# A change to a kernel

A Trainium2 kernel in Tile. Each change is traced through the code before it is run; then its result is given, and at the end why.

## The inputs

From the reference program:

~~~python
D_MODEL = 2048
BATCH = 1
SEQ = 256
DEPTH = 1
MIX_WIDTH = D_MODEL
POOL_WIDTH = MIX_WIDTH // 2
POOL_WINDOWS = (2, 4, 8, 16)
POOL_GROUP = POOL_WIDTH // len(POOL_WINDOWS)
ATTN_WIDTH = MIX_WIDTH - POOL_WIDTH
HEAD_DIM = 128
N_HEADS = ATTN_WIDTH // HEAD_DIM
DILATED_PATTERNS = ((128, 1), (512, 4), (2048, 16))
MAX_WINDOW = max(w for w, _ in DILATED_PATTERNS)
Q_BLOCK = 128
IN_WIDTH = POOL_WIDTH + 3 * ATTN_WIDTH
D_FF = 4 * D_MODEL
NORM_EPS = 1e-6
N_MEM = 256
D_MIX = D_MODEL
D_DELTA = D_MIX // 2
D_CONV = D_MIX - D_DELTA
DN_HEADS = 8
DN_HEAD_DIM = D_DELTA // DN_HEADS
DN_CONV_W = 4
DN_CHUNK = 64
CF_CONV_W = 31
XA_HEADS = 4
XA_HEAD_DIM = D_MODEL // XA_HEADS
D_FF_2 = 4 * D_MODEL
EPS = 1e-6
D_IN = 4 * D_DELTA + 2 * DN_HEADS + 2 * D_CONV
_drawn_inputs = setup_inputs
def setup_inputs(seed=0):
    out = dict(first_inputs(seed))
    for name, value in second_inputs(seed + 1).items():
        if name != "x":
            out[name + "_2"] = value
    return out
def setup_inputs(seed=0):
    import zlib
    import numpy as np
    out = dict(_drawn_inputs(seed))
    spreads = {}
    factors = {'norm_mix_g_2': 3.596,
     'dn_norm_g_2': 8.0,
     'cf_dw_b_2': 3.221,
     'cf_ln_g_2': 20.3,
     'cf_ln_b_2': 23.556,
     'norm_xa_g_2': 8.0,
     'norm_mem_g_2': 8.0,
     'norm_mlp_g_2': 12.62,
     'norm_final_g_2': 22.649}
    for name, (base, spread) in spreads.items():
        noise = np.random.default_rng([zlib.crc32(name.encode()), seed]).standard_normal(out[name].shape)
        drawn = base * np.exp(spread * noise) if base else spread * noise
        out[name] = __import__('jax').numpy.asarray(drawn.astype(out[name].dtype))
    for name, factor in factors.items():
        out[name] = (out[name] * factor).astype(out[name].dtype)
    return out
~~~

## The kernel

This version passes the check below.

~~~python
import math
from contextlib import ExitStack
import numpy as np
import concourse.bacc as bacc
import concourse.bass as bass
import concourse.tile as tile
from concourse import mybir
from concourse.bass_utils import run_bass_kernel_spmd
F32 = mybir.dt.float32
F32R = mybir.dt.float32r
I32 = mybir.dt.int32
AF = mybir.ActivationFunctionType
ALU = mybir.AluOpType
AX = mybir.AxisListType
D = 2048
T = 256
KT = D // 128
EPS = 1e-6
HEADS = 8
WINDOWS = (2, 4, 8, 16)
PATTERNS = ((128, 1), (512, 4), (2048, 16))
SLOPES = [2.0 ** (-8.0 * (h + 1) / HEADS) for h in range(HEADS)]
NEG = -1.0e30
NT = 14
RSQRT_SEED = 0x5F3759DF
VEC_COLS = [
    ("g_mix", 16), ("pool_scale", 8), ("g_pool", 8), ("g_attn", 8), ("g_mlp", 16),
    ("g_fin", 16), ("g_mix2", 16), ("g_dn", 1), ("cf_b", 8), ("ln_g", 8), ("ln_b", 8),
    ("g_xa", 16), ("g_mem", 16), ("g_mlp2", 16), ("g_fin2", 16),
    ("dn_w", 96), ("cf_w", 248), ("a_log", 8), ("dt_bias", 8),
]
VEC_OFF = {}
_o = 0
for _n, _w in VEC_COLS:
    VEC_OFF[_n] = (_o, _w)
    _o += _w
NVEC = _o
CON_COLS = [
    ("ident", 128), ("dist", 384), ("logc", 384), ("tri", 128), ("mid", 128),
    ("after", 128), ("causal", 128), ("winv", 16),
]
CON_OFF = {}
_o = 0
for _n, _w in CON_COLS:
    CON_OFF[_n] = (_o, _w)
    _o += _w
NCON = _o
def shape_constants():
    p = np.arange(128)
    c = np.zeros((128, NCON), np.float32)
    def put(name, v):
        o, w = CON_OFF[name]
        c[:, o:o + w] = v
    put("ident", np.eye(128))
    d0 = p[:, None] - p[None, :]
    d1 = 128 + p[:, None] - np.arange(256)[None, :]
    d = np.concatenate([d0, d1], axis=1)
    cnt = sum(((d >= 0) & (d <= w) & (d % s == 0)).astype(int) for w, s in PATTERNS)
    put("dist", np.where(cnt > 0, d, 0))
    put("logc", np.where(cnt > 0, np.log(np.maximum(cnt, 1)), NEG))
    s, t = p[:, None], p[None, :]
    put("tri", s <= t)
    put("mid", ((s >= 64) & (s <= t)).astype(int) - ((s < 64) & (s > t)).astype(int))
    put("after", s > t)
    put("causal", np.where(s <= t, 0.0, NEG))
    put("winv", np.broadcast_to(1.0 / (np.arange(16) + 1.0), (128, 16)))
    return c
def build(ctx, tc, a):
    nc = tc.nc
    PSUM = bass.MemoryType.PSUM
    cp = ctx.enter_context(tc.tile_pool(name="cp", bufs=1))
    wp = ctx.enter_context(tc.tile_pool(name="wp", bufs=3))
    p2 = ctx.enter_context(tc.tile_pool(name="p2", bufs=50))
    tp = ctx.enter_context(tc.tile_pool(name="tp", bufs=3))
    mm = ctx.enter_context(tc.tile_pool(name="mm", bufs=4, space=PSUM))
    sm = ctx.enter_context(tc.tile_pool(name="sm", bufs=4, space=PSUM))
    dp = ctx.enter_context(tc.tile_pool(name="dp", bufs=1, space=bass.MemoryType.DRAM))
    X = cp.tile([128, KT, T], F32, name="X")
    vec = cp.tile([128, NVEC], F32, name="vec")
    con = cp.tile([128, NCON], F32, name="con")
    ones = cp.tile([128, 1], F32, name="ones")
    avg = cp.tile([128, 128], F32, name="avg")
    def V(name, i=None, n=1):
        o, w = VEC_OFF[name]
        if i is None:
            return vec[:, o:o + w]
        return vec[:, o + i:o + i + n]
    def C(name):
        o, w = CON_OFF[name]
        return con[:, o:o + w]
    ident = C("ident")
    def big(dt=F32, name="b"):
        return p2.tile([128, 512], dt, name=name, tag="p2")
    class Packed:
        def __init__(self, n, name):
            self.t = [big(F32, name) for _ in range((n + 1) // 2)]
        def __getitem__(self, i):
            return self.t[i // 2][:, (i % 2) * 256:(i % 2) * 256 + 256]
    def tmp(name="t", w=256, dt=F32):
        return tp.tile([128, w], dt, name=name, tag="t", bufs=NT)
    def long(name):
        return tp.tile([128, 256], F32, name=name, tag="long", bufs=8)
    def tiny(w, tag="y", bufs=8):
        return tp.tile([128, w], F32, name=tag, tag=f"{tag}{w}", bufs=bufs)
    def psum(name="ps"):
        return sm.tile([128, 512], F32, name=name, tag="sm")
    def mul(out, x, y, eng=None):
        (eng or nc.vector).tensor_mul(out, x, y)
    def add(out, x, y, eng=None):
        (eng or nc.vector).tensor_add(out, x, y)
    def stt(out, x, s, y, op0, op1):
        nc.vector.scalar_tensor_tensor(out=out, in0=x, scalar=s, in1=y, op0=op0, op1=op1)
    def wload(src):
        raw = wp.tile([128, 1024], F32, name="raw", tag="raw", bufs=5)
        nc.sync.dma_start(out=raw, in_=src)
        hi = wp.tile([128, 1024], F32R, name="wH", tag="wH", bufs=3)
        nc.scalar.copy(hi, raw)
        lo = wp.tile([128, 1024], F32R, name="wL", tag="wL", bufs=3)
        nc.vector.tensor_sub(lo, raw, hi.bitcast(F32))
        return hi, lo
    def split(src, scale=None, name="a"):
        t = big(F32R, name)
        if scale is None:
            nc.scalar.copy(t[:, :256], src)
            nc.vector.tensor_sub(t[:, 256:], src, t[:, :256].bitcast(F32))
        else:
            nc.scalar.activation(t[:, :256], src, AF.Copy, scale=scale)
            stt(t[:, 256:], src, scale, t[:, :256].bitcast(F32), ALU.mult, ALU.subtract)
        return t
    def halves(ps, p=128):
        c = tmp("c")
        nc.scalar.copy(c[:p], ps[:p, 256:])
        s = tmp("s")
        add(s[:p], ps[:p, :256], c[:p])
        return s
    class Queue:
        def __init__(self, width):
            self.width, self.todo, self.active = width, [], []
        def put(self, task):
            self.todo.append(task)
        def step(self):
            while self.todo and len(self.active) < self.width:
                if self.todo[0] is None:
                    if self.active:
                        break
                    self.todo.pop(0)
                    continue
                self.active.append(self.todo.pop(0))
            for g in list(self.active):
                if next(g, STOP) is STOP:
                    self.active.remove(g)
        def drain(self):
            while self.todo or self.active:
                self.step()
    STOP = object()
    queues = []
    def pump():
        for q in queues:
            q.step()
    def gemm_f(W, groups, at, evac):
        nkg = len(at) // 8
        for group in groups:
            ps = {f: mm.tile([128, 512], F32, name="mm", tag="mm") for f in group}
            for kg in range(nkg):
                for f in group:
                    hi, lo = wload(W(f, kg))
                    for k in range(8):
                        x = at[kg * 8 + k]
                        first = kg == 0 and k == 0
                        last = kg == nkg - 1 and k == 7
                        w = slice(k * 128, k * 128 + 128)
                        nc.tensor.matmul(ps[f], lhsT=hi[:, w], rhs=x, start=first, stop=False)
                        nc.tensor.matmul(ps[f][:, :256], lhsT=lo[:, w], rhs=x[:, :256],
                                         start=False, stop=last)
            for f in group:
                evac(f, ps[f])
                pump()
    def gemm_t(W, ns, at, evac):
        for n in ns:
            ps = [mm.tile([128, 512], F32, name="mt", tag="mm") for _ in range(2)]
            for kg in range(8):
                hi, lo = wload(W(n, kg))
                for k in range(2):
                    x = at[kg * 2 + k]
                    first = kg == 0 and k == 0
                    last = kg == 7 and k == 1
                    w = slice(k * 512, k * 512 + 512)
                    for t in range(2):
                        xh = x[:, t * 128:t * 128 + 128]
                        xl = x[:, 256 + t * 128:256 + t * 128 + 128]
                        nc.tensor.matmul(ps[t], lhsT=xh, rhs=hi[:, w], start=first, stop=False)
                        nc.tensor.matmul(ps[t], lhsT=xh, rhs=lo[:, w], start=False, stop=False)
                        nc.tensor.matmul(ps[t], lhsT=xl, rhs=hi[:, w], start=False, stop=last)
                if kg % 2 == 1 and kg < 7:
                    pump()
            for t in range(2):
                evac(n, t, ps[t])
            pump()
    def rsqrt(v, w):
        r = tiny(w, "r")
        ri = r.bitcast(I32)
        nc.vector.tensor_scalar(out=ri, in0=v.bitcast(I32), scalar1=1, scalar2=None,
                                op0=ALU.logical_shift_right)
        nc.vector.tensor_scalar(out=ri, in0=ri, scalar1=-1, scalar2=RSQRT_SEED,
                                op0=ALU.mult, op1=ALU.add)
        h = tiny(w, "h")
        nc.vector.tensor_scalar(out=h, in0=v, scalar1=-0.5, scalar2=None, op0=ALU.mult)
        t = tiny(w, "t")
        for _ in range(3):
            mul(t, r, r)
            mul(t, t, h)
            stt(r, t, 1.5, r, ALU.add, ALU.mult)
        return r
    class Stat:
        def __init__(self):
            self.acc = long("acc")
            self.n = 0
        def add_sq(self, src, scale=1.0):
            if self.n == 0:
                nc.scalar.activation(self.acc, src, AF.Square, scale=scale)
            else:
                q = tmp("sq")
                nc.scalar.activation(q, src, AF.Square, scale=scale)
                add(self.acc, self.acc, q, nc.gpsimd)
            self.n += 1
        def mean(self, n, eps=EPS):
            ps = psum()
            for t in range(2):
                nc.tensor.matmul(ps[:, t:t + 1], lhsT=self.acc[:, t * 128:t * 128 + 128], rhs=ones,
                                 start=True, stop=True)
            v = tiny(2, "v")
            nc.vector.tensor_scalar(out=v, in0=ps[:, :2], scalar1=1.0 / n, scalar2=eps,
                                    op0=ALU.mult, op1=ALU.add)
            return v
        def rstd(self, n):
            return rsqrt(self.mean(n), 2)
    def bcast(r):
        ps = psum()
        for t in range(2):
            nc.tensor.matmul(ps[:, t * 128:t * 128 + 128], lhsT=r[:, t:t + 1].to_broadcast([128, 128]),
                             rhs=ident, start=True, stop=True)
        b = long("rb")
        nc.scalar.copy(b, ps[:, :256])
        return b
    nc.sync.dma_start(out=vec, in_=a["vec"])
    for i in range(4):
        nc.scalar.dma_start(out=X[:, 4 * i:4 * i + 4, :], in_=a["xT"][:, 4 * i:4 * i + 4, :])
    nc.gpsimd.dma_start(out=con, in_=a["con"])
    nc.vector.memset(ones, 1.0)
    nc.vector.memset(avg, 1.0 / 1024.0)
    def in_stage(k, gcol, stat):
        t = split(X[:, k, :], gcol)
        stat.add_sq(X[:, k, :])
        return t
    st = Stat()
    at = [in_stage(k, V("g_mix", k), st) for k in range(KT)]
    r1 = st.rstd(D)
    r1b = bcast(r1)
    pw = [big(F32, "pw") for _ in range(4)]
    for g in range(4):
        nc.gpsimd.dma_start(out=pw[g], in_=a["pool_w"][:, g, :])
    stp = Stat()
    yp = Packed(8, "yp")
    dcur = []
    def evac_u(f, ps):
        s = halves(ps)
        u = big(F32, "u")
        nc.gpsimd.memset(u[:, :16], 0.0)
        mul(u[:, 16:272], s, r1b)
        cur = u
        g = f // 2
        for j in range(g + 1):
            sh = 1 << j
            nxt = big(F32, "us")
            lo = 2 * sh - 1
            add(nxt[:, lo:272], cur[:, lo:272], cur[:, lo - sh:272 - sh], nc.gpsimd)
            cur = nxt
        w = WINDOWS[g]
        d = tmp("d")
        stt(d, cur[:, 16:272], 1.0 / w, u[:, 16:272], ALU.mult, ALU.subtract)
        e = tiny(16, "e", 3)
        mul(e[:, :w], cur[:, 16:16 + w], C("winv")[:, :w])
        nc.vector.tensor_sub(d[:, :w], e[:, :w], u[:, 16:16 + w])
        dcur.append(d)
        if f % 2 == 1:
            for o in range(2):
                po = psum()
                for c in range(2):
                    nc.tensor.matmul(po[:, :256], lhsT=pw[g][:, c * 256 + o * 128:c * 256 + o * 128 + 128],
                                     rhs=dcur[c], start=c == 0, stop=c == 1)
                i = g * 2 + o
                nc.scalar.activation(yp[i], po[:, :256], AF.Copy, scale=V("pool_scale", i))
                stp.add_sq(yp[i])
            dcur.clear()
    gemm_f(lambda f, kg: a["w_in_f"][f, kg], [[f] for f in range(8)], at, evac_u)
    vt = [[None, None], [None, None]]
    def evac_v(n, t, ps):
        vt[t][n] = big(F32, "v")
        nc.scalar.activation(vt[t][n], ps, AF.Copy, scale=r1[:, t:t + 1])
    gemm_t(lambda n, kg: a["w_in_t"][n, kg], range(2), at, evac_v)
    ymix = [None] * 16
    def norm_out(raw, gname, st, base):
        rb = bcast(st.rstd(1024))
        for i in range(8):
            y = tmp("t")
            stt(y, raw[i], V(gname, i), rb, ALU.mult, ALU.mult)
            ymix[base + i] = split(y)
    norm_out(yp, "g_pool", stp, 0)
    qk = {}
    ya = Packed(8, "ya")
    sta = Stat()
    attn_q = Queue(2)
    queues.append(attn_q)
    def attention(h):
        q, k = qk[h][:, :256], qk[h][:, 256:]
        t = big(F32, "at")[:, :384]
        stt(t, C("dist"), -SLOPES[h], C("logc"), ALU.mult, ALU.add)
        ps = psum()
        nc.tensor.matmul(ps[:, :128], lhsT=q[:, :128], rhs=k[:, :128], start=True, stop=True)
        nc.tensor.matmul(ps[:, 128:384], lhsT=q[:, 128:], rhs=k, start=True, stop=True)
        stt(t, ps[:, :384], 128.0 ** -0.5, t, ALU.mult, ALU.add)
        m = tiny(2, "m")
        nc.vector.reduce_max(m[:, 0:1], t[:, :128], axis=AX.X)
        nc.vector.reduce_max(m[:, 1:2], t[:, 128:], axis=AX.X)
        nm = tiny(2, "nm")
        nc.vector.tensor_scalar(out=nm, in0=m, scalar1=-1.0, scalar2=None, op0=ALU.mult)
        p = big(F32, "ap")[:, :384]
        l = tiny(2, "l")
        nc.scalar.activation(p[:, :128], t[:, :128], AF.Exp, bias=nm[:, 0:1], accum_out=l[:, 0:1])
        nc.scalar.activation(p[:, 128:], t[:, 128:], AF.Exp, bias=nm[:, 1:2], accum_out=l[:, 1:2])
        nc.vector.reciprocal(l, l)
        nc.scalar.activation(p[:, :128], p[:, :128], AF.Copy, scale=l[:, 0:1])
        nc.scalar.activation(p[:, 128:], p[:, 128:], AF.Copy, scale=l[:, 1:2])
        yield
        pt = psum()
        for j in range(3):
            nc.tensor.transpose(pt[:, j * 128:j * 128 + 128], p[:, j * 128:j * 128 + 128], ident)
        pts = big(F32, "apt")[:, :384]
        nc.vector.tensor_copy(pts, pt[:, :384])
        yield
        c = slice((h % 4) * 128, (h % 4) * 128 + 128)
        po = psum()
        nc.tensor.matmul(po[:, :256], lhsT=vt[0][h // 4][:, c], rhs=pts[:, :256], start=True, stop=False)
        nc.tensor.matmul(po[:, 128:256], lhsT=vt[1][h // 4][:, c], rhs=pts[:, 256:], start=False, stop=True)
        nc.scalar.copy(ya[h], po[:, :256])
        sta.add_sq(ya[h])
    def evac_qk(f, ps):
        h, is_k = f % 8, f >= 16
        s = halves(ps)
        if not is_k:
            qk[h] = big(F32, "qk")
        o = 256 if is_k else 0
        mul(qk[h][:, o:o + 256], s, r1b)
        if is_k:
            attn_q.put(attention(h))
    order = [[f] for h in range(8) for f in (8 + h, 16 + h)]
    gemm_f(lambda f, kg: a["w_in_f"][f, kg], order, at, evac_qk)
    attn_q.drain()
    norm_out(ya, "g_attn", sta, 8)
    SPLIT4 = [[0, 1, 2, 3]] + [[f] for f in range(4, 16)]
    ALLF = [[f] for f in range(16)]
    def residual(gain, rb=None, after=None):
        st = Stat()
        nxt = [None] * KT
        def evac(f, ps):
            s = halves(ps)
            if rb is not None:
                mul(s, s, rb)
            add(X[:, f, :], X[:, f, :], s)
            if gain is not None:
                nxt[f] = split(X[:, f, :], gain(f))
            st.add_sq(X[:, f, :])
            if after is not None:
                after(f)
        return evac, nxt, st
    ev, at, st = residual(lambda f: V("g_mlp", f))
    gemm_f(lambda f, kg: a["w_out_f"][f, kg], SPLIT4, ymix, ev)
    def mlp(w1, w2, at, st, gain, after=None):
        r = st.rstd(D)
        rr = tiny(2, "rr")
        mul(rr, r, r)
        rb = bcast(rr)
        for half in range(2):
            hid = []
            def evac_up(f, ps):
                s = halves(ps)
                q = tmp("t")
                stt(q, s, 0.0, s, ALU.max, ALU.mult)
                hid.append(split(q, name="h"))
            def evac_add(f, ps):
                s = halves(ps)
                mul(s, s, rb)
                add(X[:, f, :], X[:, f, :], s)
            gemm_f(lambda f, kg: a[w1][half * 32 + f, kg], [[f] for f in range(32)], at, evac_up)
            if half == 0:
                ev = evac_add
            else:
                ev, nxt, st2 = residual(gain, rb, after)
            gemm_f(lambda f, kg: a[w2][f, half * 4 + kg], ALLF, hid, ev)
        return nxt, st2
    gg = cp.tile([128, 16], F32, name="gg")
    mul(gg, V("g_fin"), V("g_mix2"))
    stg = Stat()
    at, st = mlp("w_up_f", "w_down_f", at, st, lambda f: gg[:, f:f + 1],
                 lambda f: stg.add_sq(X[:, f, :], V("g_fin", f)))
    r1 = st.rstd(D)
    m2 = stg.mean(D, 0.0)
    v2 = tiny(2, "v2")
    mul(v2, r1, r1)
    mul(v2, v2, m2)
    nc.vector.tensor_scalar(out=v2, in0=v2, scalar1=EPS, scalar2=None, op0=ALU.add)
    r2 = rsqrt(v2, 2)
    mul(r2, r2, r1)
    r1b = bcast(r1)
    cb = bcast(r2)
    half_w = cp.tile([128, 345], F32, name="half_w")
    o = VEC_OFF["dn_w"][0]
    nc.vector.tensor_scalar(out=half_w[:, :344], in0=vec[:, o:o + 344], scalar1=0.5, scalar2=None,
                            op0=ALU.mult)
    nc.vector.tensor_scalar(out=half_w[:, 344:345], in0=V("g_dn"), scalar1=0.5, scalar2=None,
                            op0=ALU.mult)
    hln = cp.tile([128, 16], F32, name="hln")
    o = VEC_OFF["ln_g"][0]
    nc.vector.tensor_scalar(out=hln, in0=vec[:, o:o + 16], scalar1=0.5, scalar2=None, op0=ALU.mult)
    def keep(name, w=16):
        return cp.tile([128, w], F32, name=name)
    def v28(x):
        return x.rearrange("p (t h) -> p t h", t=2)
    def ts(out, x, s1, s2, o0, o1=None):
        if o1 is None:
            nc.vector.tensor_scalar(out=out, in0=x, scalar1=s1, scalar2=None, op0=o0)
        else:
            nc.vector.tensor_scalar(out=out, in0=x, scalar1=s1, scalar2=s2, op0=o0, op1=o1)
    wba = tmp("wba")
    nc.sync.dma_start(out=wba, in_=a["w_ba"])
    wb = big(F32R, "wb").rearrange("p (k c) -> p k c", k=KT)
    w3 = wba.rearrange("p (k c) -> p k c", k=KT)
    nc.scalar.copy(wb[:, :, 0:16], w3)
    nc.vector.tensor_sub(wb[:, :, 16:32], w3, wb[:, :, 0:16].bitcast(F32))
    ps = mm.tile([128, 512], F32, name="mba", tag="mm")
    for k in range(KT):
        nc.tensor.matmul(ps[:16], lhsT=wb[:, k, 0:16], rhs=at[k], start=k == 0, stop=False)
        nc.tensor.matmul(ps[:16, :256], lhsT=wb[:, k, 16:32], rhs=at[k][:, :256], start=False,
                         stop=k == KT - 1)
    s = halves(ps, 16)
    baT = tmp("t")
    mul(baT[:16], s[:16], cb[:16])
    beta, gmid, eg = keep("beta"), keep("gmid"), keep("eg", 32)
    Dt = [big(F32, "Dt") for _ in range(4)]
    def gates():
        ps = psum()
        for t in range(2):
            nc.tensor.transpose(ps[:, t * 16:t * 16 + 16], baT[:16, t * 128:t * 128 + 128], ident[:16, :16])
        ba = keep("ba", 32)
        nc.vector.tensor_copy(ba, ps[:, :32])
        b3 = ba.rearrange("p (t c) -> p t c", t=2)
        nc.scalar.activation(v28(beta), b3[:, :, 0:8], AF.Tanh, scale=0.5)
        ts(beta, beta, 0.5, 0.5, ALU.mult, ALU.add)
        y, e, z, z2, pl, gl = (keep(n) for n in ("y", "e", "z", "z2", "pl", "gl"))
        for t in range(2):
            add(y[:, t * 8:t * 8 + 8], b3[:, t, 8:16], V("dt_bias"))
        nc.scalar.activation(e, y, AF.Abs)
        nc.scalar.activation(e, e, AF.Exp, scale=-1.0)
        ts(z, e, 2.0, None, ALU.add)
        nc.vector.reciprocal(z, z)
        mul(z, z, e)
        mul(z2, z, z)
        ts(pl, z2, 1.0 / 17.0, 1.0 / 15.0, ALU.mult, ALU.add)
        for n in (13, 11, 9, 7, 5, 3, 1):
            mul(pl, pl, z2)
            ts(pl, pl, 1.0 / n, None, ALU.add)
        mul(pl, pl, z)
        ts(y, y, 0.0, None, ALU.max)
        stt(y, pl, 2.0, y, ALU.mult, ALU.add)
        ea = keep("ea", 8)
        nc.scalar.activation(ea, V("a_log"), AF.Exp)
        for t in range(2):
            stt(gl[:, t * 8:t * 8 + 8], y[:, t * 8:t * 8 + 8], -1.0, ea, ALU.mult, ALU.mult)
        yield
        ps = psum()
        nc.tensor.matmul(ps[:, 0:16], lhsT=C("mid"), rhs=gl, start=True, stop=True)
        nc.tensor.matmul(ps[:, 16:32], lhsT=C("tri"), rhs=gl, start=True, stop=True)
        nc.tensor.matmul(ps[:, 32:48], lhsT=C("after"), rhs=gl, start=True, stop=True)
        nc.vector.tensor_copy(gmid, ps[:, 0:16])
        nc.scalar.activation(eg, ps[:, 16:48], AF.Exp)
        for b in (0, 2, 1, 3):
            if b < 2:
                yield
            ps = psum()
            for j in range(4):
                u = b * 4 + j
                nc.tensor.matmul(ps[:, j * 128:j * 128 + 128],
                                 lhsT=gmid[:, u:u + 1].to_broadcast([128, 128]), rhs=ident,
                                 start=True, stop=True)
            for j in range(4):
                u = b * 4 + j
                c = slice(j * 128, j * 128 + 128)
                stt(Dt[b][:, c], ps[:, c], gmid[:, u:u + 1], C("causal"), ALU.subtract, ALU.add)
            nc.scalar.activation(Dt[b], Dt[b], AF.Exp)
    delta_q = Queue(3)
    queues.append(delta_q)
    delta_q.put(gates())
    def rescale():
        for f in range(16):
            stt(X[:, f, :], X[:, f, :], V("g_fin", f), r1b, ALU.mult, ALU.mult)
            if f % 2:
                yield
    kq, vT = {}, {}
    MT = [big(F32, "MT") for _ in range(4)]
    AT = [big(F32, "AT") for _ in range(4)]
    kd = [big(F32, "kd") for _ in range(2)]
    vtk = [big(F32, "vtk") for _ in range(4)]
    hs = [keep(f"hs{h}") for h in range(8)]
    def U(tiles, u):
        return tiles[u // 4][:, (u % 4) * 128:(u % 4) * 128 + 128]
    def unit(h, t):
        return t * 8 + h
    def prep(h):
        pv = psum()
        for t in range(2):
            nc.tensor.transpose(pv[:, t * 128:t * 128 + 128], vT[h][:, t * 128:t * 128 + 128], ident)
        ps = psum()
        for j in range(4):
            nc.tensor.transpose(ps[:, j * 128:j * 128 + 128], kq[h][:, j * 128:j * 128 + 128], ident)
        ss = tiny(4, "ss")
        for j in range(4):
            q = tmp("sqt", 128)
            nc.scalar.activation(q, ps[:, j * 128:j * 128 + 128], AF.Square, accum_out=ss[:, j:j + 1])
        ts(ss, ss, EPS, None, ALU.add)
        r = rsqrt(ss, 4)
        H = hs[h]
        nc.vector.tensor_copy(H[:, 0:4], r)
        mul(H[:, 4:6], v28(beta)[:, :, h], r[:, 0:2])
        mul(H[:, 6:8], H[:, 4:6], r[:, 0:2])
        mul(H[:, 8:10], ss[:, 0:2], r[:, 0:2])
        mul(H[:, 10:11], r[:, 0:1], eg[:, 16 + h:17 + h])
        ts(H[:, 11:12], eg[:, 8 + h:9 + h], -1.0, None, ALU.mult)
        ts(H[:, 12:14], r[:, 2:4], 128.0 ** -0.5, None, ALU.mult)
        nc.scalar.activation(U(kd, h), ps[:, 0:128], AF.Copy, scale=H[:, 10:11])
        for t in range(2):
            nc.scalar.activation(U(vtk, unit(h, t)), pv[:, t * 128:t * 128 + 128], AF.Copy,
                                 scale=H[:, 8 + t:9 + t])
        yield
        sc = psum()
        view = kq[h].rearrange("p (j c) -> p j c", j=2)
        for t in range(2):
            nc.tensor.matmul(sc[:, t * 256:t * 256 + 256], lhsT=kq[h][:, t * 128:t * 128 + 128],
                             rhs=view[:, :, t * 128:t * 128 + 128], start=True, stop=True)
        for t in range(2):
            u = unit(h, t)
            stt(U(MT, u), sc[:, t * 256:t * 256 + 128], H[:, 6 + t:7 + t], U(Dt, u), ALU.mult, ALU.mult)
            stt(U(AT, u), sc[:, t * 256 + 128:t * 256 + 256], H[:, t:t + 1], U(Dt, u), ALU.mult, ALU.mult)
    def evac_qkv(f, ps):
        kind, h = f // 8, f % 8
        s = halves(ps)
        x = tmp("xc")
        mul(x, s, cb, nc.gpsimd)
        yv = tmp("yc")
        nc.scalar.activation(yv, x, AF.Copy, scale=half_w[:, f * 4 + 3:f * 4 + 4])
        for j in range(1, 4):
            stt(yv[:, j:], x[:, :256 - j], half_w[:, f * 4 + 3 - j:f * 4 + 4 - j], yv[:, j:],
                ALU.mult, ALU.add)
        th = tmp("th")
        nc.scalar.activation(th, yv, AF.Tanh)
        if kind == 0:
            kq[h] = big(F32, "kq")
            out = kq[h][:, 256:]
        elif kind == 1:
            out = kq[h][:, :256]
        else:
            out = vT[h] = tp.tile([128, 256], F32, name="vT", tag="vT", bufs=3)
        stt(out, th, 1.0, yv, ALU.add, ALU.mult)
        if kind == 2:
            delta_q.put(prep(h))
    gemm_f(lambda f, kg: a["w_qkvz_f"][f, kg], [[j * 8 + h] for h in range(8) for j in range(3)],
           at, evac_qkv)
    XA = [big(F32, "XA") for _ in range(2)]
    XB = [big(F32, "XB") for _ in range(4)]
    ymix = [None] * 16
    zs = Packed(8, "zs")
    def invert():
        for x in XA + XB:
            nc.gpsimd.memset(x, 0.0)
        db = dp.tile([4, 16, 32, 32], F32, name="db")
        for i in range(4):
            for b in range(4):
                nc.scalar.dma_start(
                    out=db[i, b * 4:b * 4 + 4].rearrange("u s c -> s u c"),
                    in_=MT[b].rearrange("p (u c) -> p u c", u=4)[32 * i:32 * i + 32, :, 32 * i:32 * i + 32])
        tb = wp.tile([64, 1024], F32, name="tb", tag="raw", bufs=5)
        nc.scalar.dma_start(out=tb, in_=db.rearrange("i u s c -> (i u) (s c)"))
        xb = wp.tile([64, 1024], F32, name="xb", tag="raw", bufs=5)
        nc.gpsimd.memset(xb, 0.0)
        nc.gpsimd.memset(xb[:, 0:1024:33], 1.0)
        t3 = tb.rearrange("p (s c) -> p s c", s=32)
        x3 = xb.rearrange("p (c s) -> p c s", c=32)
        yield
        for j in range(31):
            n = 31 - j
            w = tp.tile([64, 256], F32, name="fs", tag="t", bufs=NT)
            w3 = w[:, :n * (j + 1)].rearrange("p (i s) -> p i s", i=n)
            mul(w3, t3[:, j, j + 1:32].unsqueeze(2).to_broadcast([64, n, j + 1]),
                x3[:, j, 0:j + 1].unsqueeze(1).to_broadcast([64, n, j + 1]))
            nc.vector.tensor_sub(x3[:, j + 1:32, 0:j + 1], x3[:, j + 1:32, 0:j + 1], w3)
            if j % 8 == 7:
                yield
        dx = dp.tile([4, 16, 32, 32], F32, name="dx")
        nc.scalar.dma_start(out=dx.rearrange("i u c s -> (i u) (c s)"), in_=xb)
        xav = [x.rearrange("p (u s) -> p u s", u=8) for x in XA]
        xbv = [x.rearrange("p (u s) -> p u s", u=4) for x in XB]
        for i in range(4):
            o = (i % 2) * 32
            for b in range(2):
                nc.scalar.dma_start(out=xav[b][32 * i:32 * i + 32, :, o:o + 32],
                                    in_=dx[i, b * 8:b * 8 + 8].rearrange("u c s -> c u s"))
        for i in range(4):
            o = (i % 2) * 32
            for b in range(4):
                nc.vector.transpose(xbv[b][32 * i:32 * i + 32, :, 32 * i:32 * i + 32],
                                    xav[b // 2][32 * i:32 * i + 32, (b % 2) * 4:(b % 2) * 4 + 4, o:o + 32])
        yield
        for b in range(4):
            mt, xt = MT[b].rearrange("p (u c) -> p u c", u=4), xbv[b]
            xa = xav[b // 2][:, (b % 2) * 4:(b % 2) * 4 + 4, :]
            pairs = ((0, 32), (64, 96))
            p1 = psum()
            for l, g in pairs:
                for u in range(4):
                    nc.tensor.matmul(p1[g:g + 32, u * 32:u * 32 + 32], lhsT=mt[l:l + 32, u, g:g + 32],
                                     rhs=xa[l:l + 32, u, 0:32], start=True, stop=True)
            P = tmp("ip")
            for l, g in pairs:
                nc.scalar.copy(P[g:g + 32, :128], p1[g:g + 32, :128])
            yield
            p2_ = psum()
            for l, g in pairs:
                for u in range(4):
                    c = slice(u * 32, u * 32 + 32)
                    nc.tensor.matmul(p2_[g:g + 32, c], lhsT=xt[g:g + 32, u, g:g + 32], rhs=P[g:g + 32, c],
                                     start=True, stop=True)
                    c2 = slice(128 + u * 32, 128 + u * 32 + 32)
                    nc.tensor.matmul(p2_[l:l + 32, c2], lhsT=P[g:g + 32, c], rhs=xt[g:g + 32, u, g:g + 32],
                                     start=True, stop=True)
            pv = p2_.rearrange("p (x u c) -> p x u c", x=4, u=4)
            for l, g in pairs:
                ts(xa[g:g + 32, :, 0:32], pv[g:g + 32, 0], -1.0, None, ALU.mult)
                ts(xt[l:l + 32, :, g:g + 32], pv[l:l + 32, 1], -1.0, None, ALU.mult)
            yield
            p3 = psum()
            for u in range(4):
                nc.tensor.matmul(p3[64:128, u * 64:u * 64 + 64], lhsT=mt[0:64, u, 64:128],
                                 rhs=xa[0:64, u, 0:64], start=True, stop=True)
            P = tmp("ip")
            nc.scalar.copy(P[64:128], p3[64:128, :256])
            yield
            p4 = psum()
            for u in range(4):
                nc.tensor.matmul(p4[0:64, u * 64:u * 64 + 64], lhsT=P[64:128, u * 64:u * 64 + 64],
                                 rhs=xt[64:128, u, 64:128], start=True, stop=True)
            ts(xt[0:64, :, 64:128], p4[0:64, :256].rearrange("p (u c) -> p u c", u=4), -1.0, None, ALU.mult)
    def chain(h):
        u0, u1 = unit(h, 0), unit(h, 1)
        H = hs[h]
        ps = psum()
        nc.tensor.matmul(ps[:, :128], lhsT=U(XB, u0), rhs=U(vtk, u0), start=True, stop=True)
        W = big(F32, "W")
        U0, S, ot = W[:, 0:128], W[:, 128:256], W[:, 256:512]
        R, U1 = U0, S
        nc.scalar.activation(U0, ps[:, :128], AF.Copy, scale=H[:, 4:5])
        yield
        s1 = psum()
        nc.tensor.matmul(s1[:, :128], lhsT=U(kd, h), rhs=U0, start=True, stop=True)
        nc.tensor.matmul(s1[:, 128:256], lhsT=U(AT, u0), rhs=U0, start=True, stop=True)
        nc.vector.tensor_copy(S, s1[:, :128])
        nc.scalar.copy(ot[:, :128], s1[:, 128:256])
        yield
        zq = psum()
        nc.tensor.matmul(zq[:, :128], lhsT=kq[h][:, 128:256], rhs=S, start=True, stop=True)
        nc.tensor.matmul(zq[:, 128:256], lhsT=kq[h][:, 384:512], rhs=S, start=True, stop=True)
        stt(R, zq[:, :128], H[:, 11:12], U(vtk, u1), ALU.mult, ALU.add)
        nc.scalar.activation(ot[:, 128:], zq[:, 128:256], AF.Copy, scale=eg[:, u1:u1 + 1])
        yield
        ps = psum()
        nc.tensor.matmul(ps[:, :128], lhsT=U(XB, u1), rhs=R, start=True, stop=True)
        nc.scalar.activation(U1, ps[:, :128], AF.Copy, scale=H[:, 5:6])
        yield
        o = psum()
        nc.tensor.matmul(o[:, :128], lhsT=U(AT, u1), rhs=U1, start=True, stop=True)
        add(ot[:, 128:], o[:, :128], ot[:, 128:])
        so = tiny(2, "so")
        for t in range(2):
            q = tmp("sqt", 128)
            nc.scalar.activation(q, ot[:, t * 128:t * 128 + 128], AF.Square, accum_out=so[:, t:t + 1])
        rq = H[:, 12:14]
        mul(so, so, rq)
        mul(so, so, rq)
        ts(so, so, 1.0 / 128.0, EPS, ALU.mult, ALU.add)
        F = rsqrt(so, 2)
        mul(F, F, rq)
        for t in range(2):
            ts(ot[:, t * 128:t * 128 + 128], ot[:, t * 128:t * 128 + 128], F[:, t:t + 1], None, ALU.mult)
        yield
        pt = psum()
        for t in range(2):
            nc.tensor.transpose(pt[:, t * 128:t * 128 + 128], ot[:, t * 128:t * 128 + 128], ident)
        yo = tmp("t")
        stt(yo, pt[:, :256], half_w[:, 344:345], zs[h], ALU.mult, ALU.mult)
        ymix[h] = split(yo)
    def evac_z(f, ps):
        s = halves(ps)
        x = tmp("xc")
        mul(x, s, cb, nc.gpsimd)
        th = tmp("th")
        nc.scalar.activation(th, x, AF.Tanh, scale=0.5)
        stt(zs[f - 24], th, 1.0, x, ALU.add, ALU.mult)
    delta_q.drain()
    delta_q.width = 1
    delta_q.put(invert())
    gemm_f(lambda f, kg: a["w_qkvz_f"][f, kg], [[f] for f in range(24, 32)], at, evac_z)
    gemm_at = at
    cy, cin = Packed(8, "cy"), Packed(8, "cin")
    lsum = long("lsum")
    stl = Stat()
    conv_q = Queue(1)
    queues.append(conv_q)
    def conv(i):
        x, y = cin[i], cy[i]
        w = lambda j: half_w[:, 96 + i * 31 + 30 - j:96 + i * 31 + 30 - j + 1]
        nc.scalar.activation(y, x, AF.Identity, scale=w(0), bias=V("cf_b", i))
        z = tp.tile([128, 256], F32, name="cz", tag="cz", bufs=2)
        nc.gpsimd.memset(z[:, :1], 0.0)
        nc.scalar.activation(z[:, 1:], x[:, :255], AF.Copy, scale=w(1))
        k = 2
        for step in range(10):
            if step < 9:
                p = tmp("cp")
                nc.scalar.activation(p[:, k:], x[:, :256 - k], AF.Copy, scale=w(k))
                add(z[:, k:], z[:, k:], p[:, k:], nc.gpsimd)
                k += 1
            for _ in range(2):
                stt(y[:, k:], x[:, :256 - k], w(k), y[:, k:], ALU.mult, ALU.add)
                k += 1
            if step % 2:
                yield
        assert k == 31
        add(y, y, z)
        if i == 0:
            nc.gpsimd.tensor_copy(lsum, y)
        else:
            add(lsum, lsum, y, nc.gpsimd)
    def layer_norm():
        ps = psum()
        nc.tensor.matmul(ps[:, :256], lhsT=avg, rhs=lsum, start=True, stop=True)
        mu = long("mu")
        nc.scalar.copy(mu, ps[:, :256])
        for i in range(8):
            nc.vector.tensor_sub(cy[i], cy[i], mu)
            stl.add_sq(cy[i])
            if i % 2:
                yield
        yield
        lb = bcast(stl.rstd(1024))
        for i in range(8):
            yv = tmp("yc")
            mul(yv, cy[i], lb)
            w = tmp("xc")
            nc.scalar.activation(w, yv, AF.Identity, scale=hln[:, i:i + 1], bias=hln[:, 8 + i:9 + i])
            th = tmp("th")
            nc.scalar.activation(th, w, AF.Tanh)
            q = tmp("t")
            stt(q, th, 1.0, w, ALU.add, ALU.mult)
            ymix[8 + i] = split(q)
            if i % 2:
                yield
    def evac_glu(f, ps):
        i = f % 8
        s = halves(ps)
        if f < 8:
            mul(cin[i], s, cb)
            return
        x = tmp("xc")
        mul(x, s, cb, nc.gpsimd)
        th = tmp("th")
        nc.scalar.activation(th, x, AF.Tanh, scale=0.5)
        stt(cin[i], th, 1.0, cin[i], ALU.add, ALU.mult)
        conv_q.put(conv(i))
    mt = [None] * 16
    stm = Stat()
    def mem_prep():
        for c in range(4):
            raw = wp.tile([128, 1024], F32, name="raw", tag="raw", bufs=5)
            nc.sync.dma_start(out=raw, in_=a["memT"][:, c * 1024:c * 1024 + 1024])
            for j in range(4):
                src = raw[:, j * 256:j * 256 + 256]
                mt[c * 4 + j] = split(src, V("g_mem", c * 4 + j))
                stm.add_sq(src)
                if j % 2:
                    yield
    delta_q.drain()
    delta_q.width = 4
    for h in range(8):
        delta_q.put(chain(h))
    conv_q.put(rescale())
    delta_q.put(mem_prep())
    gemm_f(lambda f, kg: a["w_glu_f"][f, kg], [[f] for i in range(8) for f in (i, 8 + i)], at, evac_glu)
    delta_q.drain()
    conv_q.put(None)
    conv_q.put(layer_norm())
    conv_q.width = 2
    rm = stm.rstd(D)
    rmb = bcast(rm)
    vm = [[None] * 4 for _ in range(2)]
    def evac_vm(n, t, ps):
        vm[t][n] = big(F32, "vm")
        nc.scalar.activation(vm[t][n], ps, AF.Copy, scale=rm[:, t:t + 1])
    gemm_t(lambda n, kg: a["xa_wv_t"][n, kg], range(4), mt, evac_vm)
    km = Packed(16, "km")
    def evac_km(f, ps):
        s = halves(ps)
        mul(km[f], s, rmb)
    gemm_f(lambda f, kg: a["xa_wk_f"][f, kg], ALLF, mt, evac_km)
    conv_q.drain()
    ev, at, st = residual(lambda f: V("g_xa", f))
    gemm_f(lambda f, kg: a["w_out2_f"][f, kg], SPLIT4, ymix, ev)
    rx = st.rstd(D)
    sx = tiny(2, "sx")
    ts(sx, rx, 512.0 ** -0.5, None, ALU.mult)
    nsx = tiny(2, "nsx")
    ts(nsx, sx, -1.0, None, ALU.mult)
    qx = {}
    xa_q = Queue(2)
    queues.append(xa_q)
    xo = [None] * 16
    def xattn(h):
        p = big(F32, "xp")
        for t in range(2):
            ps = psum()
            for j in range(4):
                nc.tensor.matmul(ps[:, :256], lhsT=qx[4 * h + j][:, t * 128:t * 128 + 128], rhs=km[4 * h + j],
                                 start=j == 0, stop=j == 3)
            m = tiny(1, "xm")
            nc.vector.reduce_max(m, ps[:, :256], axis=AX.X)
            mul(m, m, nsx[:, t:t + 1])
            l = tiny(1, "xl")
            pt_ = p[:, t * 256:t * 256 + 256]
            nc.scalar.activation(pt_, ps[:, :256], AF.Exp, scale=sx[:, t:t + 1], bias=m, accum_out=l)
            nc.vector.reciprocal(l, l)
            ts(pt_, pt_, l, None, ALU.mult)
            yield
        pp = psum()
        for t in range(2):
            for m_ in range(2):
                nc.tensor.transpose(pp[:, m_ * 256 + t * 128:m_ * 256 + t * 128 + 128],
                                    p[:, t * 256 + m_ * 128:t * 256 + m_ * 128 + 128], ident)
        pT = big(F32, "xpT")
        nc.vector.tensor_copy(pT, pp)
        yield
        for j in range(4):
            po = psum()
            for m_ in range(2):
                nc.tensor.matmul(po[:, :256], lhsT=vm[m_][h][:, j * 128:j * 128 + 128],
                                 rhs=pT[:, m_ * 256:m_ * 256 + 256], start=m_ == 0, stop=m_ == 1)
            xo[4 * h + j] = split(po[:, :256])
    def evac_q(f, ps):
        c = tmp("c")
        nc.scalar.copy(c, ps[:, 256:])
        if f % 2 == 0:
            qx[f] = big(F32, "qx")
            qx[f + 1] = qx[f][:, 256:]
            qx[f] = qx[f][:, :256]
        add(qx[f], ps[:, :256], c)
        if f % 4 == 3:
            xa_q.put(xattn(f // 4))
    gemm_f(lambda f, kg: a["xa_wq_f"][f, kg], ALLF, at, evac_q)
    xa_q.drain()
    ev, at, st = residual(lambda f: V("g_mlp2", f))
    gemm_f(lambda f, kg: a["xa_wo_f"][f, kg], SPLIT4, xo, ev)
    _, st = mlp("mlp1_f", "mlp2_f", at, st, None)
    rb = bcast(st.rstd(D))
    for f in range(16):
        o = tmp("t")
        stt(o, X[:, f, :], V("g_fin2", f), rb, ALU.mult, ALU.mult)
        nc.sync.dma_start(out=a["out"][:, f, :], in_=o)
def tile_f(w):
    k, f = w.shape
    return np.ascontiguousarray(
        w.reshape(k // 1024, 8, 128, f // 128, 128).transpose(3, 0, 2, 1, 4)).reshape(
            f // 128, k // 1024, 128, 1024)
def tile_t(w):
    k, f = w.shape
    return np.ascontiguousarray(
        w.reshape(k // 256, 2, 128, f // 512, 512).transpose(3, 0, 2, 1, 4)).reshape(
            f // 512, k // 256, 128, 1024)
def feat(x):
    n = x.shape[1] // 128
    return np.ascontiguousarray(x.T.reshape(n, 128, x.shape[0]).transpose(1, 0, 2))
def arrange(i):
    i = {k: np.asarray(v) for k, v in i.items()}
    col = lambda v: np.ascontiguousarray(v.reshape(-1, 128).T)
    rep = lambda v: np.broadcast_to(v.reshape(1, -1), (128, v.size))
    taps = lambda w: w.reshape(w.shape[0], -1, 128).transpose(2, 1, 0).reshape(128, -1)
    parts = {
        "g_mix": col(i["norm_mix_g"]), "pool_scale": col(i["pool_scale"]),
        "g_pool": col(i["pool_out_norm_g"]), "g_attn": col(i["attn_out_norm_g"]),
        "g_mlp": col(i["norm_mlp_g"]), "g_fin": col(i["norm_final_g"]),
        "g_mix2": col(i["norm_mix_g_2"]), "g_dn": col(i["dn_norm_g_2"]),
        "cf_b": col(i["cf_dw_b_2"]), "ln_g": col(i["cf_ln_g_2"]), "ln_b": col(i["cf_ln_b_2"]),
        "g_xa": col(i["norm_xa_g_2"]), "g_mem": col(i["norm_mem_g_2"]),
        "g_mlp2": col(i["norm_mlp_g_2"]), "g_fin2": col(i["norm_final_g_2"]),
        "dn_w": taps(i["dn_conv_w_2"][0]), "cf_w": taps(i["cf_dw_w_2"][0]),
        "a_log": rep(i["dn_a_log_2"]), "dt_bias": rep(i["dn_dt_bias_2"]),
    }
    w_in, w_in2 = i["w_in"][0], i["w_in_2"][0]
    return {
        "xT": feat(i["x"][0]),
        "memT": feat(i["mem_2"][0]).reshape(128, KT * T),
        "vec": np.ascontiguousarray(np.concatenate([parts[n] for n, _ in VEC_COLS], axis=1)),
        "con": shape_constants(),
        "pool_w": np.ascontiguousarray(
            i["pool_w"][0].reshape(4, 2, 128, 256).transpose(2, 0, 1, 3)).reshape(128, 4, 512),
        "w_in_f": tile_f(w_in[:, :3072]), "w_in_t": tile_t(w_in[:, 3072:]),
        "w_out_f": tile_f(i["w_out"][0]),
        "w_up_f": tile_f(i["w_up"][0]), "w_down_f": tile_f(i["w_down"][0]),
        "w_qkvz_f": tile_f(w_in2[:, :4096]),
        "w_ba": np.ascontiguousarray(
            w_in2[:, 4096:4112].reshape(KT, 128, 16).transpose(1, 0, 2)).reshape(128, 256),
        "w_glu_f": tile_f(w_in2[:, 4112:]),
        "w_out2_f": tile_f(i["w_out_2"][0]),
        "xa_wq_f": tile_f(i["xa_wq_2"][0]), "xa_wk_f": tile_f(i["xa_wk_2"][0]),
        "xa_wv_t": tile_t(i["xa_wv_2"][0]), "xa_wo_f": tile_f(i["xa_wo_2"][0]),
        "mlp1_f": tile_f(i["mlp_w1_2"][0]), "mlp2_f": tile_f(i["mlp_w2_2"][0]),
    }
def kernel(**inputs):
    arrays = arrange(inputs)
    nc = bacc.Bacc("TRN2", target_bir_lowering=False, num_devices=1)
    aps = {n: nc.dram_tensor(n, v.shape, mybir.dt.from_np(v.dtype), kind="ExternalInput").ap()
           for n, v in arrays.items()}
    aps["out"] = nc.dram_tensor("out", (128, KT, T), F32, kind="ExternalOutput").ap()
    with tile.TileContext(nc, schedule_with_timeline_sim=True) as tc:
        with ExitStack() as ctx:
            build(ctx, tc, aps)
    r = run_bass_kernel_spmd(nc, [arrays], core_ids=[0])
    o = r.results[0]["out"]
    return np.ascontiguousarray(o.transpose(1, 0, 2).reshape(D, T).T).reshape(1, T, D)
~~~

## The check

Each version is built for the chip and then run in the instruction-level simulator with its race detector on. The run must end, and the outputs must be finite and agree with the reference within bounds. A version can fail by a data race, a semaphore race, a deadlock, NaN or inf, wrong values, a read of memory that it has not written, or a refusal by the build. The simulator fills memory that was never written with NaN and refuses most reads of bytes that still belong to an earlier tile. Tile gives a tile its slot at its first write; tiles of one tag take their slots in the order in which the code first writes them, while other ready work may be reordered; a deadlock over slots is found when the kernel is built.

## Change 1, to the kernel above

~~~diff
--- before.py
+++ after.py
@@ -21,7 +21,9 @@
 PATTERNS = ((128, 1), (512, 4), (2048, 16))
 SLOPES = [2.0 ** (-8.0 * (h + 1) / HEADS) for h in range(HEADS)]
 NEG = -1.0e30
-NT = 14
+NT = 10
+NB = 8
+NRAW = 4
 RSQRT_SEED = 0x5F3759DF
 VEC_COLS = [
     ("g_mix", 16), ("pool_scale", 8), ("g_pool", 8), ("g_attn", 8), ("g_mlp", 16),
@@ -70,7 +72,7 @@
     PSUM = bass.MemoryType.PSUM
     cp = ctx.enter_context(tc.tile_pool(name="cp", bufs=1))
     wp = ctx.enter_context(tc.tile_pool(name="wp", bufs=3))
-    p2 = ctx.enter_context(tc.tile_pool(name="p2", bufs=50))
+    p2 = ctx.enter_context(tc.tile_pool(name="p2", bufs=47))
     tp = ctx.enter_context(tc.tile_pool(name="tp", bufs=3))
     mm = ctx.enter_context(tc.tile_pool(name="mm", bufs=4, space=PSUM))
     sm = ctx.enter_context(tc.tile_pool(name="sm", bufs=4, space=PSUM))
@@ -98,6 +100,8 @@
             return self.t[i // 2][:, (i % 2) * 256:(i % 2) * 256 + 256]
     def tmp(name="t", w=256, dt=F32):
         return tp.tile([128, w], dt, name=name, tag="t", bufs=NT)
+    def bg(name, w=256):
+        return tp.tile([128, w], F32, name=name, tag="bg", bufs=NB)
     def long(name):
         return tp.tile([128, 256], F32, name=name, tag="long", bufs=8)
     def tiny(w, tag="y", bufs=8):
@@ -111,7 +115,7 @@
     def stt(out, x, s, y, op0, op1):
         nc.vector.scalar_tensor_tensor(out=out, in0=x, scalar=s, in1=y, op0=op0, op1=op1)
     def wload(src):
-        raw = wp.tile([128, 1024], F32, name="raw", tag="raw", bufs=5)
+        raw = wp.tile([128, 1024], F32, name="raw", tag="raw", bufs=NRAW)
         nc.sync.dma_start(out=raw, in_=src)
         hi = wp.tile([128, 1024], F32R, name="wH", tag="wH", bufs=3)
         nc.scalar.copy(hi, raw)
@@ -219,7 +223,7 @@
             if self.n == 0:
                 nc.scalar.activation(self.acc, src, AF.Square, scale=scale)
             else:
-                q = tmp("sq")
+                q = bg("sq")
                 nc.scalar.activation(q, src, AF.Square, scale=scale)
                 add(self.acc, self.acc, q, nc.gpsimd)
             self.n += 1
@@ -524,7 +528,7 @@
             nc.tensor.transpose(ps[:, j * 128:j * 128 + 128], kq[h][:, j * 128:j * 128 + 128], ident)
         ss = tiny(4, "ss")
         for j in range(4):
-            q = tmp("sqt", 128)
+            q = bg("sqt", 128)
             nc.scalar.activation(q, ps[:, j * 128:j * 128 + 128], AF.Square, accum_out=ss[:, j:j + 1])
         ts(ss, ss, EPS, None, ALU.add)
         r = rsqrt(ss, 4)
@@ -584,12 +588,12 @@
         db = dp.tile([4, 16, 32, 32], F32, name="db")
         for i in range(4):
             for b in range(4):
-                nc.scalar.dma_start(
+                nc.sync.dma_start(
                     out=db[i, b * 4:b * 4 + 4].rearrange("u s c -> s u c"),
                     in_=MT[b].rearrange("p (u c) -> p u c", u=4)[32 * i:32 * i + 32, :, 32 * i:32 * i + 32])
-        tb = wp.tile([64, 1024], F32, name="tb", tag="raw", bufs=5)
-        nc.scalar.dma_start(out=tb, in_=db.rearrange("i u s c -> (i u) (s c)"))
-        xb = wp.tile([64, 1024], F32, name="xb", tag="raw", bufs=5)
+        tb = tp.tile([64, 1024], F32, name="tb", tag="inv", bufs=2)
+        nc.sync.dma_start(out=tb, in_=db.rearrange("i u s c -> (i u) (s c)"))
+        xb = tp.tile([64, 1024], F32, name="xb", tag="inv", bufs=2)
         nc.gpsimd.memset(xb, 0.0)
         nc.gpsimd.memset(xb[:, 0:1024:33], 1.0)
         t3 = tb.rearrange("p (s c) -> p s c", s=32)
@@ -597,7 +601,7 @@
         yield
         for j in range(31):
             n = 31 - j
-            w = tp.tile([64, 256], F32, name="fs", tag="t", bufs=NT)
+            w = bg("fs")[:64]
             w3 = w[:, :n * (j + 1)].rearrange("p (i s) -> p i s", i=n)
             mul(w3, t3[:, j, j + 1:32].unsqueeze(2).to_broadcast([64, n, j + 1]),
                 x3[:, j, 0:j + 1].unsqueeze(1).to_broadcast([64, n, j + 1]))
@@ -605,13 +609,13 @@
             if j % 8 == 7:
                 yield
         dx = dp.tile([4, 16, 32, 32], F32, name="dx")
-        nc.scalar.dma_start(out=dx.rearrange("i u c s -> (i u) (c s)"), in_=xb)
+        nc.sync.dma_start(out=dx.rearrange("i u c s -> (i u) (c s)"), in_=xb)
         xav = [x.rearrange("p (u s) -> p u s", u=8) for x in XA]
         xbv = [x.rearrange("p (u s) -> p u s", u=4) for x in XB]
         for i in range(4):
             o = (i % 2) * 32
             for b in range(2):
-                nc.scalar.dma_start(out=xav[b][32 * i:32 * i + 32, :, o:o + 32],
+                nc.sync.dma_start(out=xav[b][32 * i:32 * i + 32, :, o:o + 32],
                                     in_=dx[i, b * 8:b * 8 + 8].rearrange("u c s -> c u s"))
         for i in range(4):
             o = (i % 2) * 32
@@ -628,7 +632,7 @@
                 for u in range(4):
                     nc.tensor.matmul(p1[g:g + 32, u * 32:u * 32 + 32], lhsT=mt[l:l + 32, u, g:g + 32],
                                      rhs=xa[l:l + 32, u, 0:32], start=True, stop=True)
-            P = tmp("ip")
+            P = bg("ip")
             for l, g in pairs:
                 nc.scalar.copy(P[g:g + 32, :128], p1[g:g + 32, :128])
             yield
@@ -650,7 +654,7 @@
             for u in range(4):
                 nc.tensor.matmul(p3[64:128, u * 64:u * 64 + 64], lhsT=mt[0:64, u, 64:128],
                                  rhs=xa[0:64, u, 0:64], start=True, stop=True)
-            P = tmp("ip")
+            P = bg("ip")
             nc.scalar.copy(P[64:128], p3[64:128, :256])
             yield
             p4 = psum()
@@ -689,7 +693,7 @@
         add(ot[:, 128:], o[:, :128], ot[:, 128:])
         so = tiny(2, "so")
         for t in range(2):
-            q = tmp("sqt", 128)
+            q = bg("sqt", 128)
             nc.scalar.activation(q, ot[:, t * 128:t * 128 + 128], AF.Square, accum_out=so[:, t:t + 1])
         rq = H[:, 12:14]
         mul(so, so, rq)
@@ -703,7 +707,7 @@
         pt = psum()
         for t in range(2):
             nc.tensor.transpose(pt[:, t * 128:t * 128 + 128], ot[:, t * 128:t * 128 + 128], ident)
-        yo = tmp("t")
+        yo = bg("yo")
         stt(yo, pt[:, :256], half_w[:, 344:345], zs[h], ALU.mult, ALU.mult)
         ymix[h] = split(yo)
     def evac_z(f, ps):
@@ -733,7 +737,7 @@
         k = 2
         for step in range(10):
             if step < 9:
-                p = tmp("cp")
+                p = bg("cp")
                 nc.scalar.activation(p[:, k:], x[:, :256 - k], AF.Copy, scale=w(k))
                 add(z[:, k:], z[:, k:], p[:, k:], nc.gpsimd)
                 k += 1
@@ -761,13 +765,13 @@
         yield
         lb = bcast(stl.rstd(1024))
         for i in range(8):
-            yv = tmp("yc")
+            yv = bg("yc")
             mul(yv, cy[i], lb)
-            w = tmp("xc")
+            w = bg("xc")
             nc.scalar.activation(w, yv, AF.Identity, scale=hln[:, i:i + 1], bias=hln[:, 8 + i:9 + i])
-            th = tmp("th")
+            th = bg("th")
             nc.scalar.activation(th, w, AF.Tanh)
-            q = tmp("t")
+            q = bg("t")
             stt(q, th, 1.0, w, ALU.add, ALU.mult)
             ymix[8 + i] = split(q)
             if i % 2:
@@ -788,7 +792,7 @@
     stm = Stat()
     def mem_prep():
         for c in range(4):
-            raw = wp.tile([128, 1024], F32, name="raw", tag="raw", bufs=5)
+            raw = wp.tile([128, 1024], F32, name="raw", tag="raw", bufs=NRAW)
             nc.sync.dma_start(out=raw, in_=a["memT"][:, c * 1024:c * 1024 + 1024])
             for j in range(4):
                 src = raw[:, j * 256:j * 256 + 256]
~~~

### Trace

1. The diff, in order.
- `NT` goes from 14 to 10 for tag "t"; `NB = 8` and `NRAW = 4` are new.
- Pool `p2` goes from 50 to 47 slots. `big` names tag "p2" without its own `bufs`, so 47 applies to every `big` tile.
- `bg` is new: `tp` pool, tag "bg", 8 slots of 1024 bytes.
- Tag "raw" goes from 5 to 4 slots in `wload` and `mem_prep`.
- `sq`, `sqt`, `fs`, `ip`, `yo`, `cp` and the four `layer_norm` temporaries move from "t" to "bg".
- `invert`: the `db`, `tb`, `dx` and XA transfers move from `nc.scalar` to `nc.sync`; `tb` and `xb` move from "raw" to tag "inv", 2 slots of 4096 bytes.

2. Does it still fit? With 32-byte padding:
- `cp`: X 16384, vec 2176, con 5696, ones 32, avg 512, gg 64, half_w 1408, hln 64, beta and gmid 128, eg and ba 256, six 16-wide 384, ea 32, hs 512, in all 27648.
- `wp`: 16384 + 12288 + 12288 = 40960.
- `p2`: 47 * 2048 = 96256.
- `tp`: t 10240, bg 8192, long 8192, inv 8192, vT 3072, cz 2048, eighteen tiny tags 4608, e 192, in all 44736.

The total is 209600 bytes. The Trainium skill's SBUF page gives about 208 KiB usable. It fits by about 3,200 bytes, and the growth over the old version is 2048.

3. Are the new operands legal? `bg("fs")[:64]` keeps start partition 0, like the [64, 1024] views it meets. `bg` tiles are plain F32 SBUF. The sync transfers do not cast or transpose by DMA, and hit SBUF and DRAM only. Nothing is refused here.

4. Is each moved temporary written before it is read? `q` in `add_sq` is written whole by the Square before the add. `p[:, k:]` is written and read on the same range. `P` in `invert` is written on rows `g:g + 32` or `64:128` and read on those rows. `w3` is written by `mul` before the subtraction. `xb` is zeroed in full before the diagonal memset, and `tb` is filled whole by its DMA. All close.

5. Can the 8 "bg" slots lock? The largest set held at once is in `layer_norm`: yv, w, th, q, four tiles that die within one trip. A `cp` tile dies at the gpsimd add next to it; `ip` crosses one yield, at most one at a time in `invert`. Below 8, so no cycle. For "t" at 10: `evac_qkv` holds c, s, x, yv, th, five tiles, within one evacuation; `dcur` keeps one `d` over to the next `evac_u`, whose own tiles add c, s, d. Below 10.

6. Does the sync queue lock in `invert`? The `tb` load waits on `db`, whose stores wait on MT, written by `prep` before `invert` is put in the queue. The `dx` store waits on vector work earlier in program order. The weight loads on the same queue wait on raw slots freed by copies of earlier loads. No wait points forward.

7. Does p2 at 47 still hold every live set? Phase by phase.
- Input GEMM: `at` 16, `pw` 4, `yp` 4, three for u/us, near 27.
- Attention: `at` 16, `vt` 4, `ymix` 8, `ya` 4, two qk, and t/p/pts, below 40.
- First residual: `ymix` 16 and `nxt` 15, 31.

All below 47.

8. First `mlp`. Its `at` is the `nxt` list of the residual, each entry from `split(X[:, f, :], gain(f))`, and `split` does `t = big(F32R, name)`: 16 slots. These are read by `gemm_f(lambda f, kg: a[w1][half * 32 + f, kg], ..., at, evac_up)` in both halves, so through half 0 all 16 stay live.

In half 0, `hid.append(split(q, name="h"))` takes one slot per f:
- f = 0: 16 + 1 = 17.
- f = 15: 16 + 16 = 32.
- f = 30: 16 + 31 = 47, every slot full.
- f = 31: the 48th tile has to find a slot.

The older `ymix` tiles are already dead and reused; they give nothing more.

9. Can any of the 47 be released before hid[31] is written? The hid tiles are read by `gemm_f(lambda f, kg: a[w2][f, half * 4 + kg], ALLF, hid, ev)`. With `len(hid)` 32, `nkg` is 4, and each output group reads all 32; the last reader of hid[0] is in group 15. Group 0 itself ends its accumulation with `x = at[kg * 8 + k]` at kg = 3, k = 7, which is hid[31]. `evac_add` waits for that, the four "mm" slots fill, and group 15 cannot run; hid[0..30] stay held.

The `at` tiles are released only after half 1's up GEMM, group 31. Can that be pulled ahead? Its 32 groups go through the four "mm" slots, and each needs `evac_up` to split into a p2 tile. Those tiles come after hid[31] in the tag's first-write order, so they stay behind it. Group 31 is thus out of reach too, whatever ready work is moved.

So hid[31] waits for a release that waits for hid[31]. The old 50 slots held this set of 48 with two to spare.

10. The remaining places. Half 1 peaks at 47: `at` dies with up group 31, before its 32nd hid is written, and `nxt[15]` follows down group 15. In the z GEMM, `at` 16, MT 4, AT 4, kd 2, vtk 4, kq 8, XA 2, XB 4 and zs 4 also come to 48 while `invert` runs, but that is later. The second `mlp` repeats 16 + 32.

11. Weighing. The slot cycle at hid[31] follows from a count of 48 against 47, on every schedule, and is met in the scheduling of the first MLP, before any run. No race, unwritten read or space refusal was found ahead of it. The forecast is a deadlock over p2 slots, reported when the kernel is built.

Verdict before the run: it deadlocks (chance of passing: 3 in 100).

### Result

The version deadlocked.

~~~text
DeadlockException: Deadlock detected!
Tile cz_14183 (needed by I-14184, InstMemset from kernel.py::735) is waiting for a slot of tag 'cz' (without tag= or offset=, a tile's tag is its name) of pool 'tp' (bufs=2); all of that tag's slots are held by cz_13481, cz_14044.
Tile h_4910 (needed by I-4911, InstTensorCopy from kernel.py::128) is waiting for a slot of tag 'p2' of pool 'p2' (bufs=47); all of that tag's slots are held by a_2446, a_2455, a_2466, a_2477, a_2533, a_2589, a_2645, a_2701, a_2757, a_2813, a_2869, a_2925, a_2981, a_3037, a_3093, a_3149, h_3236, h_3290, h_3344, h_3398, h_3452, h_3506, h_3560, h_3614, h_3668, h_3722, h_3776, h_3830, h_3884, h_3938, h_3992, h_4046, h_4100, h_4154, h_4208, h_4262, h_4316, h_4370, h_4424, h_4478, h_4532, h_4586, h_4640, h_4694, h_4748, h_4802, h_4856.
Tile wH_5201 (needed by I-5202, InstTensorCopy from kernel.py::121) is waiting for a slot of tag 'wH' (without tag= or offset=, a tile's tag is its name) of pool 'wp' (bufs=3); all of that tag's slots are held by wH_4982, wH_5077, wH_5172.
Tile raw_5294 (needed by I-5295, InstDMACopy from kernel.py::119) is waiting for a slot of tag 'raw' (without tag= or offset=, a tile's tag is its name) of pool 'wp' (bufs=4); all of that tag's slots are held by raw_5199, raw_5221, raw_5243, raw_5265.
If the tiles on a line above must be live at the same time, raise bufs= for their tag or give some of them another tag.
  line 943, in kernel: with tile.TileContext(nc, schedule_with_timeline_sim=True) as tc:
~~~

## Trying a fix

Steps 8 and 9 found it: the waiting p2 tile `h_4910` is `hid[31]`, and the 47 holders are 16 `a_` tiles and 31 `h_` tiles. The `bufs=47` line is at fault. A repair can supply the 48th slot, which also covers step 10's other peaks of 48.

~~~diff
--- before.py
+++ after.py
@@ -73,5 +73,5 @@
     cp = ctx.enter_context(tc.tile_pool(name="cp", bufs=1))
     wp = ctx.enter_context(tc.tile_pool(name="wp", bufs=3))
-    p2 = ctx.enter_context(tc.tile_pool(name="p2", bufs=47))
+    p2 = ctx.enter_context(tc.tile_pool(name="p2", bufs=48))
     tp = ctx.enter_context(tc.tile_pool(name="tp", bufs=3))
     mm = ctx.enter_context(tc.tile_pool(name="mm", bufs=4, space=PSUM))
~~~

With 48 slots both MLPs fit exactly, as does the z GEMM. The `xa_wk_f` GEMM also peaks there: `mt` 16, `vm` 8, `ymix` 16, `km` 8. No phase counted needs 49. The new total is 211648 bytes, about 1,200 below the usable space of about 212,800, so an unseen reservation is the main space risk. The "bg", "inv" and "raw" counts stay within their slots, and no operand changes. Chance of passing: 90 in 100.

The patched version passed the check.

The patched version passed, so 48 slots carry every phase and 211648 bytes fit; it was not run on a chip. The patch cures the fault and gives up only one of the three p2 slots the change took away. One forecast count is false: "`ymix` 16" beside `mt` 16. `layer_norm` is unfinished at f = 14, so that peak is 47: 16, 8, 8, `ymix` 14 and one `cy` tile.

## Why change 1 failed

Tiles live together need a slot each, and here work reordered within the tag's first-write order cannot lower that need. This follows from the code: `at` is reread in the second trip of `for half in range(2)`, while every down group reads the whole of `hid`. The original kernel's 50 slots protected these lines; the patched version's 48 meet the largest count with none to spare.

On a chip. The build stops while the instructions are being ordered, so no program exists and nothing reaches a chip.

The trace in hindsight. The forecast was right, and steps 8 and 9 decided it.

Step 9 is false in "the four "mm" slots fill": likely the three wH slots fill first, held by down groups 0, 1 and 2, and group 3's first load gets none. The conclusion stands, since group 15 is out of reach either way.

Step 2's 209600 bytes recounts correctly. The 48 in step 10's z GEMM was not reached in the failing run; the patched version's 48 slots cover that count and the second `mlp`, each exactly.

To carry over. When a change lowers the slot count of a shared tag, count the tiles live together in each phase, here one list reread by a later half plus a full list being built, and compare the largest of these counts with the new number of slots.
